# A change to a kernel

A Trainium2 kernel in Tile. Each change is traced through the code before it is run; then its result is given, and at the end why.

## The inputs

From the reference program:

~~~python
D_MODEL = 1024
BATCH = 1
SEQ = 512
DEPTH = 1
HEAD_DIM = 64
ROPE_THETA = 10000.0
RMS_EPS = 1e-6
NEG_INF = -1e30
Q_BLOCK = 64
A_HEADS = 8
IDX_HEADS = 8
IDX_DIM = 32
DSA_TOPK_MAX = 256
B_HEADS = 8
B_KV_HEADS = 2
B_GROUP = B_HEADS // B_KV_HEADS
CMP_LEN = 32
CMP_STRIDE = 16
CMP_HIDDEN = 128
SLC_LEN = 64
SLC_TOPN = 16
WINDOW = 512
N_GROUPS = 4
EXPERTS_PER_GROUP = 8
N_EXPERTS = N_GROUPS * EXPERTS_PER_GROUP
TOP_K_INNER = 2
D_EXPERT = 256
MOE_BLOCK = 256
IN_SPLITS = (A_HEADS * HEAD_DIM, HEAD_DIM, HEAD_DIM, IDX_HEADS * IDX_DIM, IDX_DIM, IDX_HEADS,
             B_HEADS * HEAD_DIM, 6 * B_KV_HEADS * HEAD_DIM, 3 * B_HEADS, D_MODEL, D_MODEL)
IN_WIDTH = sum(IN_SPLITS)
SPLIT_POINTS = tuple(int(v) for v in np.cumsum(IN_SPLITS)[:-1])
DEPTH_2 = 2
MIX_WIDTH = D_MODEL
ATT_WIDTH = MIX_WIDTH // 2
FOURIER_WIDTH = MIX_WIDTH - ATT_WIDTH
N_HEADS = 8
HEAD_DIM_2 = ATT_WIDTH // (2 * N_HEADS)
V_HEAD_DIM = 2 * HEAD_DIM_2
N_FGROUPS = 4
Q_BLOCK_2 = 128
def setup_inputs(seed=0):
    out = dict(first_inputs(seed))
    for name, value in second_inputs(seed + 1).items():
        if name != "x":
            out[name + "_2"] = value
    return out
def setup_inputs(seed=0):
    import zlib
    import numpy as np
    out = dict(_drawn_inputs(seed))
    spreads = {}
    factors = {'pe_k': 8.0,
     'b_group': 8.0,
     'b_expert': 8.0,
     'norm_final': 2.699,
     'ln_in_g_2': 5.126,
     'ln_in_b_2': 3.022,
     'subln_g_2': 38.45,
     'b_f_2': 34.529,
     'ln1_g_2': 3.953,
     'ln1_b_2': 3.587,
     'ln2_g_2': 3.871,
     'ln2_b_2': 10.131}
    for name, (base, spread) in spreads.items():
        noise = np.random.default_rng([zlib.crc32(name.encode()), seed]).standard_normal(out[name].shape)
        drawn = base * np.exp(spread * noise) if base else spread * noise
        out[name] = jnp.asarray(drawn.astype(out[name].dtype))
    for name, factor in factors.items():
        out[name] = (out[name] * factor).astype(out[name].dtype)
    return out
~~~

## The kernel

This version passes the check below. Parts that the changes do not touch are left out, as marked.

~~~python
import math
from contextlib import ExitStack
import numpy as np
import concourse.bass as bass
import concourse.tile as tile
from concourse import mybir
import concourse._compat as _compat
def _warn_once_fixed(msg, *args, **kwargs):
    kwargs.pop("level", None)
_compat.warn_once_per_call_stack = _warn_once_fixed
_compat.log.warn_once_per_call_stack = _warn_once_fixed
try:
# ... lines 13 to 25 left out
D = 1024
NT = 4
KT = 8
# ... lines 29 to 88 left out
class Kernel:
    def __init__(self, ctx, tc, I):
        self.ctx, self.tc, self.nc, self.I = ctx, tc, tc.nc, I
# ... lines 92 to 96 left out
        self.hd = self.dr.tile([T, D], F32, name="hd", bufs=1)
# ... lines 98 to 127 left out
    def weave(self, chain, fill, ratio):
        live, owed, held = True, 0.0, False
        def step():
            nonlocal live, owed, held
            try:
                rest = next(fill)
                held = rest == "hold"
                if rest and not held:
                    owed -= rest
# ... lines 137 to 169 left out
    def flush(self, tiles=NT):
# ... lines 171 to 201 left out
    def pool(self, name, bufs=1, side="right", gap=0):
# ... lines 203 to 210 left out
    def wtile(self, src, kn, cols):
        raw, hi, lo = (self.wbuf(n, [128, kn, cols]) for n in "rhl")
        self.nc.sync.dma_start(raw, src)
# ... lines 214 to 219 left out
        for i in range(0, kn, kn // n):
            a = slice(i, i + kn // n)
            self.split(hi[:, a], lo[:, a], raw[:, a], hi_eng=eng and (self.nc.vector, None)[TUNE["hv"]], lo_eng=eng)
# ... lines 223 to 279 left out
    def gemmM(self, w2d, xh, xl, korder, sink, head=None, late=8):
        kt = len(korder)
        for c in range(2):
# ... lines 283 to 301 left out
            rest = []
            while done < kt:
                n = min(2, kt - done)
                rest.append((unit(done, n), done))
                done += n
            for t in range(NT):
                for (u, ks), base in rest:
# ... lines 309 to 330 left out
    def to_T(self, x, hh, hl, t):
        nc = self.nc
        for f in range(0, KT, 4):
# ... lines 334 to 340 left out
    def first_norm(self, hT, b1, ix):
        nc, I = self.nc, self.I
        xs = [b1.tile([128, 2, D], F32, tag=n, name="x") for n in ("vraw", "vhi")]
        gj = ix.tile([128, 3, D], F32, tag="QI", name="gj")
        def load(t):
            nc.sync.dma_start(xs[t // 2][:, t % 2], I["x"][0, t * 128:(t + 1) * 128])
        def norm(t):
            x = xs[t // 2][:, t % 2]
            with self.tc.high_priority():
                ss = ix.tile([128, 1], F32, tag="rn_s", name="rn_s", bufs=2)
                nc.scalar.activation(gj[:, 1 + t % 2], x, AF.Square, accum_out=ss)
                rs = self.rstd(ix, ss, 1.0 / D, 1e-6, t == 1)
                nc.vector.scalar_tensor_tensor(x, x, rs, gj[:, 0], op0=OP.mult, op1=OP.mult)
            return lambda: self.to_T(x, hT[0], hT[1], t)
        def rest():
# ... lines 356 to 359 left out
        nc.sync.dma_start(gj[:, 0], I["norm_mix"].to_broadcast([128, D]))
# ... lines 361 to 363 left out
        return rest
    def rope_tables(self, rt):
        nc, I = self.nc, self.I
# ... lines 367 to 373 left out
        for n in range(2):
# ... lines 375 to 380 left out
            rest = 2.0 * math.pi
            for step in (1 / 32, 2.0 ** -21, 0):
                c1 = math.floor(rest / step) * step if step else rest
                rest -= c1
# ... lines 385 to 392 left out
    def mixer1(self, hT):
        nc, I = self.nc, self.I
# ... lines 395 to 402 left out
        rest = self.first_norm(hT, b1, ix)
# ... lines 404 to 462 left out
        def pair_tiles(c0, dim, key):
            got = []
            def load():
                hi = [self.wbuf("h", [128, KT, 128]) for _ in range(2)]
                lo = [self.wbuf("l", [128, KT, 128]) for _ in range(2)]
                for k in range(0, KT, 4):
                    raw = self.wbuf("r", [128, 4, 256])
                    nc.sync.dma_start(raw, w[k * 128:(k + 4) * 128, c0:c0 + 256].rearrange("(k p) n -> p k n", p=128))
                    for f in range(2):
                        r = raw.rearrange("p k (h f d) -> p k h f d", f=2, d=dim // 2)[:, :, :, f]
# ... lines 473 to 503 left out
        kraw = b1.tile([128, KT, 352], F32, tag="kraw", name="kraw")
        def k_tiles():
# ... lines 506 to 508 left out
            rest()
            out = []
            for f in range(2):
                hi, lo = (self.wbuf(n, [128, KT, 128]) for n in "hl")
# ... lines 513 to 515 left out
            hi, lo = (self.wbuf(n, [128, KT, 128]) for n in "hl")
# ... lines 517 to 540 left out
        def proj_tok():
            raw = b1.tile([128, KT, 352], F32, name="vraw")
            hi = b1.tile([128, KT, 352], F32R, name="vhi")
            lo = b1.tile([128, KT, 352], F32R, tag="kraw", name="vlo")
            wv = w.rearrange("(k p) n -> p k n", p=128)
            for c, n, m in ((0, "va", 64), (64, "v_slc", 128), (192, "v_win", 128), (320, "wi", 8), (328, "gb", 24)):
                a = slice(c, c + m)
                nc.sync.dma_start(raw[:, :, a], wv[:, :, W_IN[n]:W_IN[n] + m])
                self.split(hi[:, :, a], lo[:, :, a], raw[:, :, a])
            for t in range(NT):
                ps = self.bank()
                a = slice(t * 128, (t + 1) * 128)
                for k in range(KT):
                    self.mm3(ps[:, :352], hh[:, k, a], hl[:, k, a], hi[:, k], lo[:, k], k == 0, k == KT - 1)
# ... lines 555 to 570 left out
        def compress():
# ... lines 572 to 595 left out
            for which in "kv":
# ... lines 597 to 599 left out
                for c in range(0, 16, 8):
                    raw = self.wbuf("r", [128, 8, 128])
                    hl1 = cp.tile([128, 8, 2, 128], F32R, tag="w1", name="w1", bufs=2)
                    nc.sync.dma_start(raw, w1[:, c:c + 8])
                    self.split(hl1[:, :, 0], hl1[:, :, 1], raw)
# ... lines 605 to 713 left out
    def attend1(self, hT, DR, B, top_k, rt):
        nc, I = self.nc, self.I
# ... lines 716 to 718 left out
        tiles, rows, out, bias_of, bias = {}, {}, {}, {}, []
# ... lines 720 to 734 left out
        def sums(kind, i, nm, z):
# ... lines 736 to 741 left out
            if kind != "D":
# ... lines 743 to 747 left out
        def q_part(kind, i):
            n = {"D": "qa", "S": "qr", "W": "qr", "C": "qn"}[kind]
# ... lines 750 to 756 left out
            yield ({"D": "qa"}.get(kind, "qb")), 4.0
# ... lines 758 to 762 left out
            if kind == "C":
# ... lines 764 to 772 left out
                nc.vector.tensor_reduce(nm, s, axis=AX.X, op=OP.max, negate=True)
                nc.vector.tensor_add(s, s, nm[:, :, None].to_broadcast([128, 8, 32]))
                def tail():
                    nc.scalar.activation(s, s, AF.Exp)
                    nc.vector.tensor_reduce(z, s, axis=AX.X, op=OP.add)
                    self.after(TUNE["qt2"], lambda: sums(kind, i, nm, z))
                self.after(TUNE["qt1"], tail)
            else:
                if kind == "D" and i:
                    yield ("mask", i), 1.0
                for h in range(8):
                    v = {"D": 0, "S": 1 + h // 4, "W": 3 + h // 4}[kind]
# ... lines 785 to 787 left out
                    if kind == "D" and i:
# ... lines 789 to 791 left out
                    nc.vector.tensor_reduce(nm[:, h:h + 1], ps[:, :wd], axis=AX.X, op=OP.max, negate=True)
# ... lines 793 to 809 left out
        def k_part(kind, i):
# ... lines 811 to 813 left out
            for g in range(2):
# ... lines 815 to 817 left out
                v = {"D": 0, "S": 1 + g, "W": 3 + g, "C": g}[kind]
                nj = 1 if kind == "C" else i + 1
                def pv(j, ph, pl, po=out[g], g=g, v=v):
# ... lines 821 to 831 left out
                    d = DR["oa" if kind == "D" else "ob"]
                    nc.sync.dma_start(d[g * 256:(g + 1) * 256, i * 128:(i + 1) * 128].rearrange("(a p) t -> p a t", p=128), o)
                    made[kind == "D"] += 1
                for j in range(nj):
# ... lines 836 to 841 left out
                    else:
# ... lines 843 to 845 left out
                        if kind == "D" and i:
# ... lines 847 to 883 left out
        def units():
            us = [(k, i) for i in TUNE["o1"] for k in "SWC"] + [("D", i) for i in TUNE["o2"]]
            for n in range(len(us) + 2):
                if n < len(us):
                    if us[n][0] == "D" and us[n][1]:
# ... lines 889 to 905 left out
        def end():
# ... lines 907 to 910 left out
            self.acc = [None] * KT
            for q in range(0, KT, 2):
# ... lines 913 to 927 left out
    def merge(self, DR):
        nc, I, tc = self.nc, self.I, self.tc
# ... lines 930 to 936 left out
        mh, ml = (mp.tile([128, KT, T], F32R, name=n) for n in ("mh", "ml"))
# ... lines 938 to 942 left out
        for k in range(0, 4, 2):
            a = slice(k, k + 2)
            raw = self.wbuf("r", [128, 2, T])
            nc.sync.dma_start(raw, DR["oa"].rearrange("(k p) t -> p k t", p=128)[:, a])
            hi, lo = both[:, 0, a], both[:, 1, a]
            self.split(hi, lo, raw)
            oa += [(hi[:, i], lo[:, i]) for i in range(2)]
        m = [None] * KT
        for q in range(0, KT, 2):
# ... lines 952 to 957 left out
        r = xp.tile([128, NT, D], F32, name="r")
        for t in range(NT):
            nc.sync.dma_start(r[:, t], I["x"][0, t * 128:(t + 1) * 128])
        self.H2 = H2h, H2l = [self.h2.tile([128, NT, D], F32R, tag=n, name=n) for n in ("H2h", "H2l")]
# ... lines 962 to 974 left out
        def sink(t, c, ps):
            with tc.high_priority():
# ... lines 977 to 980 left out
                if c:
                    v = rp.tile([128, 1], F32, tag="rs_v", name="rs_v", bufs=2)
                    rs[t] = rp.tile([128, 1], F32, tag="rs_r", name="rs_r", bufs=NT)
                    nc.vector.tensor_scalar(v, ss[:, t, 0:1], ss[:, t, 1:2], D * 1e-6, op0=OP.add, op1=OP.add)
# ... lines 985 to 1000 left out
        self.gemmM(I["w_out"][0], lambda k, a: mh[:, k, a], lambda k, a: ml[:, k, a], list(range(KT)), sink, late=TUNE["lw"])
        self.drain()
        R.held = []
# ... lines 1004 to 1011 left out
        R.held, R.half = None, halves[NT - 1]
# ... lines 1013 to 1031 left out
        I = self.I
# ... lines 1033 to 1055 left out
    def router_weights(self):
        nc, I = self.nc, self.I
        self.tp, self.tclose = self.pool("rt", side="left")
        self.wr = raw = self.tp.tile([128, KT, 36], F32, name="wr")
        gw = self.tp.tile([128, KT], F32, name="gw")
        nc.gpsimd.dma_start(gw, I["norm_ffn"][0].rearrange("(k p) -> p k", p=128))
        self.rbias = self.tp.tile([128, 36], F32, name="bias")
        for src, b, a, n in (("w_group", "b_group", 0, 4), ("w_expert", "b_expert", 4, 32)):
            nc.gpsimd.dma_start(raw[:, :, a:a + n], I[src][0].rearrange("(k p) n -> p k n", p=128))
# ... lines 1065 to 1067 left out
        self.after(TUNE["rs"], lambda: nc.vector.scalar_tensor_tensor(
            raw, raw, 32.0, gw[:, :, None].to_broadcast([128, KT, 36]), op0=OP.mult, op1=OP.mult))
    def router(self):
        nc, I, mp, rp = self.nc, self.I, self.mp, self.tp
        names = (f"x{i}" for i in range(1000))
        tl = lambda *s: rp.tile([128, *s], F32, name=next(names))
        wr, bias, tri = self.wr, self.rbias, self.tri
# ... lines 1075 to 1086 left out
        before = rp.tile([128, NT + 1, 32], F32R, name="before")
# ... lines 1088 to 1117 left out
        def choose(t, ac, rs):
# ... lines 1119 to 1123 left out
            nc.vector.tensor_reduce(gm, lt, axis=AX.X, op=OP.max)
            nc.vector.scalar_tensor_tensor(eq, lt, gm, i4, op0=OP.is_equal, op1=OP.mult)
            nc.vector.tensor_reduce(at, eq, axis=AX.X, op=OP.min)
# ... lines 1127 to 1140 left out
        def places(t):
# ... lines 1142 to 1146 left out
            with self.tc.high_priority():
# ... lines 1148 to 1151 left out
                nc.vector.tensor_reduce(self.pos[:, :, t], prod, axis=AX.X, op=OP.add)
                self.first_rows(t)
            nc.scalar.activation(rows[:, t], p, AF.Copy)
        def rest():
# ... lines 1156 to 1160 left out
            with self.tc.issue_after(self.gate):
                z = tl(NT)
                nc.scalar.activation(ge, ge, AF.Exp)
                nc.vector.tensor_reduce(z, ge, axis=AX.X, op=OP.add)
# ... lines 1165 to 1173 left out
        def blocks():
# ... lines 1175 to 1178 left out
            nc.vector.tensor_reduce(nb, ex.rearrange("p k e -> p e k"), axis=AX.X, op=OP.add)
# ... lines 1180 to 1196 left out
            nc.vector.tensor_reduce(self.pos2, prod2, axis=AX.X, op=OP.add)
# ... lines 1198 to 1222 left out
        R.logits, R.rest, R.close = logits, rest, self.tclose
# ... lines 1224 to 1232 left out
    def experts(self, R):
        nc, I, tc = self.nc, self.I, self.tc
# ... lines 1235 to 1245 left out
        def scaled(X, ps, u, ns, both=False):
            for i in range(2):
                x, p, g = X[:, 2 * u + i], ps[:, i * ns:(i + 1) * ns], self.gx[:, u, i:i + 1]
# ... lines 1249 to 1252 left out
        def gather(S, ns, X):
            for kt in range(0, KT, 2):
# ... lines 1255 to 1260 left out
                scaled(X, ps, kt // 2, ns)
# ... lines 1262 to 1265 left out
                for t in range(NT):
                    self.mm(ps[:m, q * 6:q * 6 + 6], S[:, t, q * m:(q + 1) * m], V[:, t], t == 0, t == NT - 1)
            s = ms.tile([128, np_, 6], F32, tag="si", name="si")[:m]
            w = ms.tile([128, 6, np_], F32, tag="sw", name="sw", bufs=3)[:m]
            idx = ms.tile([128, np_], I32, tag="ix", name="ix", bufs=3)[:m]
            nc.vector.tensor_copy(s, ps[:m, :6 * np_].rearrange("p (q n) -> p q n", n=6))
            nc.vector.tensor_tensor(w[:, 1], s[:, :, 5], eh, op=OP.is_equal)
            nc.vector.tensor_scalar(w[:, 2], w[:, 1], -1.0, 1.0, op0=OP.mult, op1=OP.add)
            nc.vector.tensor_add(w[:, 3:5].rearrange("p a q -> p q a"), s[:, :, 1:5:2], s[:, :, 2:5:2])
            nc.vector.tensor_mul(w[:, 3:5], w[:, 1:3], w[:, 3:5])
            nc.vector.tensor_add(w[:, 0], w[:, 3], w[:, 4])
            nc.vector.tensor_scalar(w[:, 1], s[:, :, 0], 0.0, 4095.0, op0=OP.is_equal, op1=OP.mult)
            nc.vector.scalar_tensor_tensor(w[:, 1], s[:, :, 0], -1.0, w[:, 1], op0=OP.add, op1=OP.add)
            nc.vector.tensor_copy(idx, w[:, 1])
            return w[:, 0], idx
        def up(X, n, unit):
            ps = self.bank()
            for u in range(4):
                ws = [unit("u", u) for _ in range(n)]
                for i in range(2):
                    for e, (w, _) in enumerate(ws):
                        r = slice(e * 64, e * 64 + 64)
                        self.mm(ps[r], X[:, 2 * u + i, r], w[:, i * 512:(i + 1) * 512], u == 0 and i == 0,
                                u == 3 and i == 1)
                for _, free in ws:
                    free()
            return ps
        def mid(ps, w, m):
            s = wp.tile([128, 256], F32, tag="s", name="s")[:m]
            nc.scalar.activation(s, ps[:m, :256], AF.Silu)
            nc.vector.scalar_tensor_tensor(s, ps[:m, 256:], w, s, op0=OP.mult, op1=OP.mult)
            return s
        def turn(s, m):
            ps = self.bank()
            f = s.rearrange("s (q i) -> s i q", i=2)
            for i in range(2):
                nc.tensor.transpose(ps[:, i * m:(i + 1) * m], f[:, i], self.ident[:m, :m])
            A = wp.tile([128, 2, 128], F32, tag="A", name="A")[:, :, :m]
            nc.scalar.activation(A, ps[:, :2 * m].rearrange("p (i s) -> p i s", i=2), AF.Copy)
            return A
        def down(A, n, unit, out):
            ps = [self.bank() for _ in range(2)]
            for i in range(2):
                ws = [unit("d", i) for _ in range(n)]
                for c in range(2):
                    for e, (w, _) in enumerate(ws):
                        r = slice(e * 64, e * 64 + 64)
                        self.mm(ps[c][r], A[:, i, r], w[:, c * 512:(c + 1) * 512], i == 0, i == 1)
                for _, free in ws:
                    free()
            for c in range(2):
                out(c, ps[c])
        def to_rows(Y, m):
            def out(c, ps):
                y = Y[:m, c * 512:(c + 1) * 512]
                if c:
                    nc.vector.tensor_copy(y, ps[:m])
                else:
                    nc.scalar.activation(y, ps[:m], AF.Copy)
            return out
        def scatter(Y, idx, m):
            self.last = nc.gpsimd.indirect_dma_start(out=self.hd, out_offset=bass.IndirectOffsetOnAxis(ap=idx, axis=0),
                                         in_=Y[:m], in_offset=None, bounds_check=T - 1, oob_is_err=False,
                                         compute_op=OP.add)
        def chunk(c):
            S = self.S
            if c:
                pos = ms.tile([128, 2, NT], F32, tag="pc", name="pc")
                nc.vector.tensor_scalar(pos, self.pos, -256.0 * c, None, op0=OP.add)
                S = choose(pos, 256)
            yield
            X = wp.tile([128, KT, 256], F32, tag="X", name="X")
            if c:
                yield from gather(S, 256, X)
            else:
                for u in range(4):
                    scaled(X, R.banks[u], u, 256, True)
            got[c] = X, S
            if c:
                info(c)
# ... lines 1346 to 1352 stand in the diff
            n = nc.values_load(self.nblk[0:1, 0:1], min_val=0, max_val=16)
            with tc.For_i(0, n, 1):
                le = wp.tile([128, 32], F32, tag="le", name="le")
                eb = wp.tile([128, 1], F32, tag="eb", name="eb")
                nc.vector.tensor_scalar(le, self.cum, blk, None, op0=OP.is_le)
                nc.vector.tensor_reduce(eb, le, axis=AX.X, op=OP.add)
                nc.vector.tensor_copy(eid, eb[0:1])
                e = nc.values_load(eid[0:1, 0:1], engines=[mybir.EngineType.SP], min_val=0, max_val=31)
                off = wp.tile([128, 1], F32, tag="off", name="off")
                nc.vector.tensor_scalar(off, blk, 64.0, None, op0=OP.mult)
                pos = ms.tile([128, 2, NT], F32, tag="pc", name="pc")
                nc.vector.tensor_scalar(pos, self.pos2, off, None, op0=OP.subtract)
                S = choose(pos, 64)
                w, idx = slot_info(S, eb[:64], 1, 64)
# ... lines 1367 to 1373 stand in the diff
                down(A, 1, unit, to_rows(Y, 64))
                scatter(Y, idx, 64)
                nc.vector.tensor_scalar(blk, blk, 1.0, None, op0=OP.add)
        unit = lambda kind, k: self.next_unit()
        got = {}
        first = chunk(0)
        next(first)
        wp, wclose = self.pool("mw", 2, gap=72)
        self.run(first)
        R.rest()
        R.close()
        def xr(all=0):
            x = self.wx.tile([128, 2, 512], F32R, tag="xr", name="Yr", bufs=self.MB[0])
            return x if all else x[:, 0]
        def halves(out):
            def f(c, ps):
                out.append((xr(), xr()))
                self.split(*out[c], ps)
            return f
        prev = None
        Y14, Y15 = [], []
        for p in range(17):
            c = p // 2
            if p % 2 == 0:
                nxt = chunk(c + 1) if c + 1 < 8 else iter(())
            if p < 16:
                X = got[c][0][:, :, p % 2 * 128:p % 2 * 128 + 128]
                if p % 2 == 0:
                    next(nxt, None)
                ps = up(X, 2, unit)
                if not p:
# ... lines 1405 to 1414 stand in the diff
            next(nxt, None)
            if prev:
                if p < 15:
                    Y = wp.tile([128, D], F32, tag="Y", name="Y", bufs=1)
                    down(A, 2, unit, to_rows(Y, 128))
                    scatter(Y, prev[1], 128)
                else:
                    back = self.to_tokens(got[7][1], xr(1).rearrange("p k n -> p (k n)"))
                    down(A, 2, unit, halves(Y14))
            if p % 2:
                self.run(nxt)
            prev = s, idx[:, p % 2:p % 2 + 1]
        hd = self.hd.rearrange("(t p) d -> p t d", p=128)
        x1 = self.h2.tile([128, NT, D], F32, tag="H2h", name="x1")
        for t in range(NT):
            nc.sync.dma_start(x1[:, t], hd[:, t])
        rows = []
        for n, src in (("h", "norm_final"), ("l", "ln_in_g_2"), ("h", "ln_in_b_2")):
            row = self.w.tile([128, D], F32, tag="w" + n, name="row", bufs=self.WB[n])
            nc.sync.dma_start(row, I[src].rearrange("(o n) -> o n", o=1).to_broadcast([128, D]))
            rows.append(row)
        down(A, 2, unit, halves(Y15))
        wclose()
        wyclose()
        msclose()
        nh = self.new_hT()
        p, close = self.pool("fo", 2, side="left")
        sums = [[self.bank() for _ in range(2)] for _ in range(NT)]
        for t in range(NT):
            for ps, ya, yb in zip(sums[t], Y14, Y15):
                for i, y in enumerate((*ya, *yb)):
                    self.mm(ps, back[:, t, i // 2], y, i == 0, False)
            for c, ps in enumerate(sums[t]):
                self.mm(ps, self.ident, x1[:, t, c * 512:(c + 1) * 512], False, True)
        self.wxclose()
        self.mclose()
        self.h2close()
        return self.first_out(nh, sums, rows, p, close)
    def to_tokens(self, S, back):
        nc = self.nc
        back = back.rearrange("p (t a n) -> p t a n", t=NT, a=2)
        for a in range(2):
            ps = self.bank()
            for t in range(NT):
                nc.tensor.transpose(ps[:, t * 128:(t + 1) * 128], S.bitcast(F32)[:, t, a * 128:(a + 1) * 128],
                                    self.ident)
            nc.scalar.activation(back[:, :, a], ps.rearrange("p (t n) -> p t n", t=NT), AF.Copy)
        return back
    def first_out(self, nh, xs, rows, p, close):
        nc = self.nc
        gf, g, b = rows
        nc.vector.tensor_scalar(g, g, 32.0, None, op0=OP.mult)
        for t, ps in enumerate(xs):
            a = slice(t * 128, (t + 1) * 128)
            x = p.tile([128, D], F32, name="x", bufs=NT)
            u = p.tile([128, D], F32, name="u", bufs=2)
            j = p.tile([128, D], F32, name="j", bufs=1)
            ss, mm = (p.tile([128, 2], F32, tag=n, name=n) for n in ("ss", "mm"))
            q, m, vs = (p.tile([128, 1], F32, tag=n, name=n) for n in ("q", "m", "vs"))
            for c in range(2):
                cs = slice(c * 512, (c + 1) * 512)
                nc.vector.scalar_tensor_tensor(u[:, cs], ps[c], 1.0, gf[:, cs], op0=OP.mult, op1=OP.mult,
                                               accum_out=mm[:, c:c + 1])
                nc.scalar.activation(j[:, cs], ps[c], AF.Square, accum_out=ss[:, c:c + 1])
            nc.vector.tensor_scalar(m, mm[:, 0:1], mm[:, 1:2], -1.0 / D, op0=OP.add, op1=OP.mult)
            nc.scalar.activation(j, u, AF.Square, bias=m, accum_out=vs)
            nc.vector.tensor_scalar(q, ss[:, 0:1], ss[:, 1:2], 1e-5, op0=OP.add, op1=OP.mult)
            nc.vector.tensor_scalar(q, q, vs, 1e-11 * D, op0=OP.add, op1=OP.add)
            nc.gpsimd.tensor_tensor(q, q, self.mhalf, op=OP.pow)
            nc.vector.scalar_tensor_tensor(u, u, m, g, op0=OP.add, op1=OP.mult)
            for c in range(2):
                cs = slice(c * 512, (c + 1) * 512)
                if c < TUNE["fx"][t]:
                    nc.scalar.activation(x[:, cs], u[:, cs], AF.Copy, scale=q)
                    nc.gpsimd.tensor_add(x[:, cs], x[:, cs], b[:, cs])
                else:
                    nc.vector.scalar_tensor_tensor(x[:, cs], u[:, cs], q, b[:, cs], op0=OP.mult, op1=OP.add)
            nc.gpsimd.dma_start(self.hd[a], x)
            if t < 2:
                self.to_T(x, nh[0], nh[1], t)
# ... lines 1495 to 1498 left out
    def new_hT(self):
        p, close = self.pool("hT", side="left")
        hh = p.tile([128, KT, T], F32R, name="hTh")
        hl = p.tile([128, KT, T], F32R, name="hTl")
        return hh, hl, close
    def ffn(self, l, hT, last=None):
        nc, I = self.nc, self.I
# ... lines 1506 to 1533 left out
    def rows(self):
        p, close = self.pool("r", side="left")
        r = p.tile([128, NT, D], F32, name="r")
# ... lines 1537 to 1542 left out
    def norm_gemm(self, w, xh, xl, korder, g, b, last=None, head=None, rows=None):
# ... lines 1544 to 1554 left out
        g = self.row_bcast(sp, g, D, "lng")
        b = self.row_bcast(sp, b, D, "lnb")
# ... lines 1557 to 1579 left out
    def mixer2(self, l, hT):
        nc, I = self.nc, self.I
# ... lines 1582 to 1596 left out
        nc.vector.tensor_reduce(ls, lj, axis=AX.X, op=OP.add)
# ... lines 1598 to 1652 left out
        def q_phase(j):
# ... lines 1654 to 1657 left out
            for i in range(NT):
                for r in range(4):
# ... lines 1660 to 1663 left out
                    nc.vector.tensor_reduce(nm[:, i, r:r + 1], ps, axis=AX.X, op=OP.max, negate=True)
# ... lines 1665 to 1732 left out
        def norm(j, op, sq):
# ... lines 1734 to 1742 left out
            def rest():
# ... lines 1744 to 1747 left out
            tails.append(self.after(TUNE["sq2"] if j < 3 else 0.0, rest))
# ... lines 1749 to 1832 left out
    def fourier_weights(self, l, ap):
        nc, I = self.nc, self.I
        mh, ml = (ap.tile([128, 4, 2, 128], F32R, name=n, bufs=1) for n in ("mh", "ml"))
        raw = self.wbuf("r", [128, 6, 128])
        cc, wf = raw[:, :2], raw[:, 2:]
# ... lines 1838 to 1847 left out
        nc, I = self.nc, self.I
# ... lines 1849 to 1913 left out
def kernel(**inputs):
# ... lines 1915 to 1918 left out
    arrays, I = {}, {}
# ... lines 1920 to 1922 left out
        I[name] = nc.dram_tensor(f"in_{name}_dram", a.shape, mybir.dt.from_np(a.dtype), kind="ExternalInput").ap()
    out = nc.dram_tensor("out_0_dram", (T, D), F32, kind="ExternalOutput").ap()
# ... lines 1925 to 1927 left out
    return r.results[0]["out_0_dram"].reshape(1, T, D)
~~~

## The check

Each version is built for the chip and then run in the instruction-level simulator with its race detector on. The run must end, and the outputs must be finite and agree with the reference within bounds. A version can fail by a data race, a semaphore race, a deadlock, NaN or inf, wrong values, a read of memory that it has not written, or a refusal by the build. The simulator fills memory that was never written with NaN and refuses most reads of bytes that still belong to an earlier tile. Tile gives a tile its slot at its first write; tiles of one tag take their slots in the order in which the code first writes them, while other ready work may be reordered; a deadlock over slots is found when the kernel is built.

## Change 1, to the kernel above

~~~diff
--- before.py
+++ after.py
@@ -1346,7 +1346,8 @@
         def info(c):
             got[c] += slot_info(got[c][1], self.ehalf[:, 2 * c:2 * c + 2], 2, 128)
         def rest_of_rows():
-            Xs, Y = (wp.tile([128, n], F32, name="rest", tag=f"rest{n}", bufs=1) for n in (KT * 64, D))
+            flat = wp.tile([128, 2560], F32, tag="X", name="flat")
+            Xs, Y = flat[:, :512], flat[:, 1536:]
             blk = mp.tile([128, 1], F32, name="blk")
             nc.vector.memset(blk, 0.0)
             eid = mp.tile([1, 1], I32, name="eid")
@@ -1367,7 +1368,7 @@
                 X = Xs.rearrange("p (k s) -> p k s", k=KT)
                 self.run(gather(S, 64, X))
                 def unit(kind, k):
-                    raw = wp.tile([128, D], F32, tag="Y", name="Y", bufs=1)
+                    raw = flat[:, 512:1536]
                     nc.sync.dma_start(raw, self.unit_src(kind, e, k))
                     return raw, lambda: None
                 A = turn(mid(up(X, 1, unit), w, 64), 64)
@@ -1405,10 +1406,10 @@
                     info(0)
                 w, idx = got[c][2:]
                 s = mid(ps, w[:, p % 2:p % 2 + 1], 128)
-            if not p:
-                rest_of_rows()
             if prev:
                 A = turn(prev[0], 128)
+            if p == 15:
+                rest_of_rows()
             if p == 16:
                 break
             next(nxt, None)
~~~

### Trace

1. Diff hunks in order.
   - Hunk 1: `Xs` (512 columns) and `Y` (1024) become slices 0:512 and 1536:2560 of `flat`, a [128, 2560] F32 tile of `wp` tag "X". The tags rest512 and rest1024 go.
   - Hunk 2: the loop's weight `raw` becomes `flat[:, 512:1536]`, leaving tag "Y".
   - Hunk 3: `rest_of_rows()` moves from p=0, before `turn`, to p=15, after `turn(prev[0], 128)`.

2. Do the three slices overlap? Columns 0–511, 512–1535 and 1536–2559 sum to 2560 and are disjoint. `Xs.rearrange("p (k s) -> p k s", k=KT)` gives 8 × 64 = 512. A unit of width D = 1024 fills `raw` exactly, and `w[:, i*512:(i+1)*512]` and `w[:, c*512:(c+1)*512]` stay inside it. All three are F32, as before.

3. Space: tag "X" held [128, 8, 256] F32, 8192 bytes, in 2 slots; the larger tile makes that 10240 each, +4096. The removed tags held 2048 + 4096 = 6144 at `bufs=1`. Net is −2048 bytes per partition, so the pool shrinks.

4. Can `flat` get a slot? Chunks 0..7 first write eight "X" tiles, and `flat` is the ninth. At p=15, `up(X, 2, unit)` for chunk 7 precedes the call, and chunk 6's tile was last read by `up` at p=13. Chunk 6's slot is therefore free without help from anything after the loop. At p=14 `nxt = iter(())`, so no tenth tile queues behind it. At p=0 this tile would have stood among chunks still to come; at p=15 it does not.

5. Does tag "s" (2 slots) block? At p=15 the live tiles are s(14), in `prev`, and s(15), just made by `mid`. s(15) is held until p=16. The loop's `mid` needs a third. `A = turn(prev[0], 128)` now stands before the call and is the last reader of s(14), which frees that slot. The reordering closes it.

6. Tag "A" (2 slots): A(14) lives across the loop until `down(A, 2, unit, halves(Y14))`. The other slot held A(13), read at p=14 by `down`, hence free. The loop's `turn` takes it, and p=16 reuses a free one. `A` inside `rest_of_rows` is local, so the outer `A` is not replaced; the same holds for `S`, `X`, `w`, `idx`.

7. Does `choose(pos, 64)` evict S of chunk 7, which `to_tokens(got[7][1], ...)` reads later? The body of `choose` is left out. At old p=0, `next(nxt, None)` had already run `S = choose(pos, 256)` for chunk 1, whose gather came after the loop. One chunk S across the loop was thus already accommodated; now it is again one, chunk 7's. Tags "sw" and "ix" have 3 buffers, and chunk 6's idx was last used by the p=14 scatter.

8. Weight reuse in one trip: u=0 loads `raw`, two matmuls read it, and u=1 overwrites it; then d=0 and d=1. It used to rotate through a one-slot tag; now write-after-read on the same tile region must order it. Tile tracks RAW/WAR/WAW through access history and generates the semaphores. Between trips the back edge is a drain plus all-engine barriers, which also covers `Y` against the previous scatter.

9. Is anything read unwritten? `gather` covers kt = 0, 2, 4, 6, so `scaled` writes all eight k of `X`; `to_rows(Y, 64)` writes both halves of rows 0–63, and the scatter reads `Y[:64]`. With n = 0 nothing reads `flat`.

10. Inputs at the later time: `self.nblk`, `self.cum`, `self.pos2` were already read after `R.close()`, and `mclose()`, `msclose()` and `wclose()` come after p=15. Their allocation lines are left out, but no printed line between p=0 and p=15 rewrites them.

11. Output order: the loop's `compute_op=OP.add` scatter now follows the p=14 scatter. The Trainium skill warns that accumulates on the same bytes need the earlier one's semaphore; `self.hd` is a pool tile, so Tile adds that wait, and the `x1` loads from `hd` follow as well. Addition order changes only rounding.

12. `self.last` now names the scatter in the loop body instead of the one at p=14. No printed line reads it, and nothing printed makes this a fault.

13. Weighing: no certain fault emerges. The riskiest new access is the loop's "s" tile while s(15) lives, closed by `turn(prev[0], 128)` before the call; the residual doubt is `self.last`. The forecast is a pass.

Verdict before the run: it passes the check (chance of passing: 80 in 100).

### Result

The version passed the check. It also gave the right result on a Trainium2 chip.

## Why change 1 passed

A near version deadlocked:

~~~text
DeadlockException: Deadlock detected!
Tile s_7284 (needed by I-7138, BassTileLoopBlock from kernel.py::1355) is waiting for a slot of tag 's' (without tag= or offset=, a tile's tag is its name) of pool 'mw' (bufs=2); all of that tag's slots are held by s_7076, s_7117.
Tile wr_7813 (needed by I-7816, InstDMACopy from kernel.py::213) is waiting for a slot of tag 'wr' (without tag= or offset=, a tile's tag is its name) of pool 'w' (bufs=2); all of that tag's slots are held by wr_7754, wr_7769.
[cut]
~~~

From that version to this one:

~~~diff
--- before.py
+++ after.py
@@ -1407,8 +1407,8 @@
                 w, idx = got[c][2:]
                 s = mid(ps, w[:, p % 2:p % 2 + 1], 128)
+            if prev:
+                A = turn(prev[0], 128)
             if p == 15:
                 rest_of_rows()
-            if prev:
-                A = turn(prev[0], 128)
             if p == 16:
                 break
~~~

The tightest place is tag "s" of pool `mw`, opened by `self.pool("mw", 2, gap=72)`. At p=15, `prev[0]` is the tile made at p=14, and `s = mid(ps, w[:, p % 2:p % 2 + 1], 128)` has just made a second. The dynamic loop in `rest_of_rows()` makes a third through `turn(mid(up(X, 1, unit), w, 64), 64)`.

In this version `A = turn(prev[0], 128)` stands before the call. Its two transposes are the last readers of the p=14 tile, so one slot frees before the loop needs it. The p=15 tile keeps the other until p=16.

The near version called `rest_of_rows()` first. The message gives the loop block I-7138 needing s_7284 while s_7076 and s_7117 hold both slots: likely the p=14 and p=15 tiles. The only reader that could release the older one came after the loop in code order, and the build found the cycle. The 'wr' wait in pool 'w' is likely a consequence.

The deciding rule is the task's slot rule, that tiles of one tag are first written in code order, with `bufs=2` from the code and the message. In the kernel before the change, the call stood at p=0, where `prev` was None and only one "s" tile was live.

The trace in hindsight. Step 5 decided it: three "s" tiles against two slots, with `turn(prev[0], 128)` freeing the p=14 one. The near version's message confirms that count. Recounted: 512 + 1024 + 1024 = 2560 columns, and 2 × 2048 − 6144 = −2048 bytes. The pass shows no fault, on this run's inputs and executed paths, in what the trace left open: chunk 7's S across the loop (step 7, where `choose` is left out), the inputs of step 10, and the moved `self.last` (step 12). Steps 7, 10 and 12 rested partly on left-out lines. The correct result on the chip bears out the whole version there; it does not isolate those steps.

To carry over. When a call that holds a dynamic loop and takes a tile of a rotating tag is moved inside a pipelined loop, count the tiles of that tag live at the new place, and, where they fill its slots, check that the last reader of the oldest stands before the call in code order.
